# A change to a kernel

A Trainium2 kernel in raw Bass. Each change is traced through the code before it is run; then its result is given, and at the end why.

## The inputs

From the reference program:

~~~python
D_MODEL = 1024
BATCH = 1
SEQ = 256
DEPTH = 1
POOL_WINDOWS = (2, 4, 8, 16)
POOL_GROUPS = len(POOL_WINDOWS)
POOL_GROUP_W = 128
POOL_W = POOL_GROUPS * POOL_GROUP_W
GDN_HEADS = 8
GDN_DK = 128
GDN_DV = 128
GDN_W = GDN_HEADS * GDN_DK
GDN_CONV = 4
GDN_CHUNK = 64
N_BRANCH = 2
IN_SPLITS = (POOL_W,
             POOL_W + 3 * GDN_W,
             POOL_W + 4 * GDN_W,
             POOL_W + 4 * GDN_W + GDN_HEADS,
             POOL_W + 4 * GDN_W + 2 * GDN_HEADS)
IN_W = POOL_W + 4 * GDN_W + 2 * GDN_HEADS + N_BRANCH * D_MODEL
N_EXPERTS = 32
TOP_K = 4
EXPERT_HIDDEN = D_MODEL
SWIGLU_LIMIT = 7.0
SWIGLU_ALPHA = 1.702
MOE_BLOCK = 128
RMS_EPS = 1e-6
ADA_INIT_SCALE = 0.5
kernel_name = "hybrid_pool_gdn_moe_adaln"
_drawn_inputs = setup_inputs
def setup_inputs(seed: int = 0) -> dict:
    key = jax.random.key(seed)
    ks = jax.random.split(key, 26)
    L, D = DEPTH, D_MODEL
    nrm = lambda k, shape: jax.random.normal(k, shape, jnp.float32)
    fan = lambda k, shape, fan_in: nrm(k, shape) * fan_in ** -0.5
    dt = jnp.exp(jax.random.uniform(ks[11], (L, GDN_HEADS), jnp.float32,
                                    minval=math.log(1e-3), maxval=math.log(1e-1)))
    return {
        "x": nrm(ks[0], (BATCH, SEQ, D)),
        "c": nrm(ks[1], (BATCH, D)),
        "ada_w": fan(ks[2], (L, D, 6 * D), D) * ADA_INIT_SCALE,
        "ada_b": 0.01 * nrm(ks[3], (L, 6 * D)),
        "norm_mix_g": 1.0 + 0.05 * nrm(ks[4], (L, D)),
        "norm_ffn_g": 1.0 + 0.05 * nrm(ks[5], (L, D)),
        "w_in": fan(ks[6], (L, D, IN_W), D),
        "conv_w": fan(ks[7], (L, GDN_CONV, 3 * GDN_W), GDN_CONV),
        "pool_w": fan(ks[8], (L, POOL_GROUPS, POOL_GROUP_W, POOL_GROUP_W), POOL_GROUP_W),
        "pool_scale": 1.0 + 0.05 * nrm(ks[9], (L, POOL_W)),
        "a_log": jnp.log(jax.random.uniform(ks[10], (L, GDN_HEADS), jnp.float32, minval=1.0, maxval=16.0)),
        "dt_bias": dt + jnp.log(-jnp.expm1(-dt)),
        "gdn_norm_g": 1.0 + 0.05 * nrm(ks[12], (L, GDN_DV)),
        "w_pool_out": fan(ks[13], (L, POOL_W, D), POOL_W),
        "w_gdn_out": fan(ks[14], (L, GDN_W, D), GDN_W),
        "w_out": fan(ks[15], (L, D, D), D),
        "router_w": fan(ks[16], (L, D, N_EXPERTS), D),
        "router_b": 0.01 * nrm(ks[17], (L, N_EXPERTS)),
        "exp_w1": fan(ks[18], (L, N_EXPERTS, D, 2 * EXPERT_HIDDEN), D),
        "exp_b1": 0.01 * nrm(ks[19], (L, N_EXPERTS, 2 * EXPERT_HIDDEN)),
        "exp_w2": fan(ks[20], (L, N_EXPERTS, EXPERT_HIDDEN, D), EXPERT_HIDDEN),
        "exp_b2": 0.01 * nrm(ks[21], (L, N_EXPERTS, D)),
        "final_norm_g": 1.0 + 0.05 * nrm(ks[22], (D,)),
    }
def setup_inputs(seed=0):
    import zlib
    import numpy as np
    out = dict(_drawn_inputs(seed))
    spreads = {}
    factors = {'ada_b': 3.364,
     'norm_mix_g': 3.447,
     'pool_scale': 5.152,
     'a_log': 3.572,
     'gdn_norm_g': 7.455,
     'router_b': 49.232,
     'exp_b1': 64.0,
     'exp_b2': 64.0,
     'norm_ffn_g': 8.0}
    for name, (base, spread) in spreads.items():
        noise = np.random.default_rng([zlib.crc32(name.encode()), seed]).standard_normal(out[name].shape)
        drawn = base * np.exp(spread * noise) if base else spread * noise
        out[name] = __import__('jax').numpy.asarray(drawn.astype(out[name].dtype))
    for name, factor in factors.items():
        out[name] = (out[name] * factor).astype(out[name].dtype)
    return out
~~~

## The kernel

This version passes the check below. Parts that the changes do not touch are left out, as marked.

~~~python
from contextlib import ExitStack
import numpy as np
import concourse.bass as bass
from concourse import mybir
F32 = mybir.dt.float32
I32 = mybir.dt.int32
U32 = mybir.dt.uint32
ALU = mybir.AluOpType
ACT = mybir.ActivationFunctionType
AX = mybir.AxisListType
P = 128
D = 1024
S = 256
T = S // P
KC = D // P
HEADS = 8
HG = 4
HALF = P // 2
LEVELS = (2, 4, 8, 16, 32, 64)
WINDOWS = (2, 4, 8, 16)
POOL_W = 512
GDN_W = 1024
TAPS = 4
E = 32
TOPK = 4
SLOTS = 64
MAX_BLOCKS = E + TOPK * S // SLOTS
RING = 6
CW = 512
EPS = 1e-6
LIMIT = 7.0
ALPHA = 1.702
COL_POOL = 0
COL_QKV = POOL_W
COL_Z = COL_QKV + 3 * GDN_W
COL_BA = COL_Z + GDN_W
COL_GATE = COL_BA + 2 * HEADS
ROW_ADA_B = 0
ROW_C = 48
ROW_G1 = 56
ROW_G2 = 64
ROW_POOL = 72
ROW_GDN = 76
ROWS = 77
CONST = {}
# ... lines 46 to 52 left out
CONST_W = _at
# ... lines 54 to 57 left out
    def put(name, a):
        o, w = CONST[name]
        c[:, o:o + w] = a
# ... lines 61 to 81 left out
def program(nc, x, c, ada_w, ada_b, norm_mix_g, norm_ffn_g, w_in, conv_w, pool_w, pool_scale, a_log,
            dt_bias, gdn_norm_g, w_pool_out, w_gdn_out, w_out, router_w, router_b, exp_w1, exp_b1,
            exp_w2, exp_b2, final_norm_g, const, out):
    with ExitStack() as ctx:
        ctx.enter_context(nc.allow_non_contiguous_dma(reason="small parameter rows"))
        def sb(name, shape, dt=F32):
            return ctx.enter_context(nc.sbuf_tensor(name, shape, dt))
        def sem(name):
            return ctx.enter_context(nc.semaphore(name))
        ring = sb("ring", [P, RING, KC, CW])
        consts = sb("consts", [P, CONST_W])
        region_x = sb("region_x", [P, 2048])
        region_h = sb("region_h", [P, 2048])
        qkv = sb("qkv", [P, 24, S])
# ... lines 96 to 98 left out
        cols = sb("cols", [P, ROWS])
        conv_cols = sb("conv_cols", [P, TAPS, 24])
        mod = sb("mod", [P, 48])
        scale1 = sb("scale1", [P, KC])
        scale2 = sb("scale2", [P, KC])
        c_act = sb("c_act", [P, KC])
        rw = sb("rw", [P, KC, E])
        rb = sb("rb", [P, E])
        stat = sb("stat", [P, 2, 4])
# ... lines 108 to 110 left out
        small = sb("small", [P, 48])
        blocks_i = sb("blocks_i", [1, 2 * P + 1], I32)
        def const_tile(name):
            o, w = CONST[name]
            return consts[:, o:o + w]
        ident = const_tile("ident")
        ones = const_tile("ones")
        def over_heads(tile):
            return tile.unsqueeze(1).to_broadcast([P, HG, P])
        def per_head(a):
            return a.unsqueeze(2).to_broadcast([P, HG, P])
        xt = region_x[:, :].rearrange("p (t d) -> p t d", t=T)
        hT = region_h[:, :].rearrange("p (c s) -> p c s", c=KC)
# ... lines 124 to 132 left out
        wba = work[:, 8704:8832].rearrange("p (c n) -> p c n", c=KC)
        rows = work[:, 8832:8960]
        conv_rows = work[:, 8960:9088]
        ada_sum = region_z[:, :, :].rearrange("p (b a h) s -> p b a (h s)", b=2, a=2)
        def matrices(tensor, i):
            return tensor[:, i * 1024:(i + 1) * 1024].rearrange("p (t h n) -> p t h n", t=T, h=HG)
        decay = matrices(region_x, 0)
# ... lines 140 to 152 left out
        def take(n, parts=P):
            nonlocal m
            a = work[0:parts, m:m + n]
            m += n
            return a
# ... lines 158 to 191 left out
        bank = [ctx.enter_context(nc.psum_tensor(f"bank{i}", [P, 512], F32)) for i in range(8)]
        def pair(i):
            return bank[i][:, :].rearrange("p (a s) -> p a s", a=2)
        def quad(i):
            return bank[i][:, :].rearrange("p (h n) -> p h n", h=HG)
        const_in = sem("const_in")
        rows_in = sem("rows_in")
        x_in = sem("x_in")
        early_in = sem("early_in")
        b_in = sem("b_in")
        fin_in = sem("fin_in")
        out_done = sem("out_done")
        landed = [sem(f"landed{i}") for i in range(RING)]
        used = [sem(f"used{i}") for i in range(RING)]
        vec_chain = sem("vec_chain")
        pe_rows = sem("pe_rows")
        vec_cols = sem("vec_cols")
        act_c = sem("act_c")
        act_xsq = sem("act_xsq")
        act_xrms = sem("act_xrms")
        vec_xn = sem("vec_xn")
        pe_xT = sem("pe_xT")
        vec_adastep = sem("vec_adastep")
        vec_ada = sem("vec_ada")
        pe_ada = sem("pe_ada")
        vec_hT = sem("vec_hT")
# ... lines 218 to 322 left out
        vec_out = sem("vec_out")
        def cut(w, lo, n=CW):
            return w[0, :, lo:lo + n].rearrange("(c p) n -> p c n", p=P)
        def slot_as(i, c):
            return ring[:, i, :, :].rearrange("p c n -> p (c n)").rearrange("p (c n) -> p c n", c=c)
        chunks = [("ada", cut(ada_w, CW * i)) for i in range(4)]
        for i in range(6):
            chunks += [("qkv", cut(w_in, COL_QKV + CW * i)), ("ada2", cut(ada_w, CW * (4 + i)))]
        chunks += [("ada2", cut(ada_w, CW * 10)), ("pool", cut(w_in, COL_POOL)), ("ada2", cut(ada_w, CW * 11))]
# ... lines 332 to 334 left out
        chunks += [("gate1", cut(w_in, COL_GATE + D + CW * i)) for i in range(2)]
        chunks += [("gdn_out", cut(w_gdn_out, CW * i)) for i in range(2)]
        chunks += [("w_out", cut(w_out, CW * i)) for i in range(2)]
        chunk_no = {}
        for n, (kind, _) in enumerate(chunks):
            chunk_no.setdefault(kind, []).append(n)
        USES = len(chunks) // RING
# ... lines 342 to 344 left out
        def w_slot(n, j, k):
            return ring[:, n % RING, k, j * P:(j + 1) * P]
        block = ctx.enter_context(nc.Block())
        def further_blocks(eng, body):
            eng.wait_ge(vec_route, 1)
            count = eng.value_load(blocks_i[0:1, 2 * P:2 * P + 1], min_val=E, max_val=MAX_BLOCKS)
            with eng.Fori(1, count) as n:
                body(n)
            return count
        def at_least(eng, sem_, value):
            if not isinstance(value, int) or value > 0:
                eng.wait_ge(sem_, value)
        def expert_of(eng, n):
            return eng.value_load(blocks_i[0:1, bass.ds(n, 1)], min_val=0, max_val=E - 1)
        def start_of(eng, n):
            return eng.value_load(blocks_i[0:1, bass.ds(n + P, 1)], min_val=0, max_val=S - SLOTS)
        @block.sync
        def _(sp):
            sp.dma_start(rows[ROW_C:ROW_C + 8, :], c.rearrange("b (r n) -> (b r) n", n=P)).then_inc(rows_in, 16)
            sp.dma_start(rows[ROW_ADA_B:ROW_ADA_B + 48, :],
                         ada_b.rearrange("l (r n) -> (l r) n", n=P)).then_inc(rows_in, 16)
            sp.dma_start(consts[:, :], const).then_inc(const_in, 16)
            for t in range(T):
                sp.dma_start(xt[:, t, :], x[0, t * P:(t + 1) * P, :]).then_inc(x_in, 16)
            sp.wait_ge(rows_in, 16 * 10)
            for n, (kind, src) in enumerate(chunks):
                if n >= RING:
                    sp.wait_ge(used[n % RING], n // RING)
                dst = slot_as(n % RING, 4) if kind == "pool_out" else ring[:, n % RING, :, :]
                sp.dma_start(dst, src).then_inc(landed[n % RING], 16)
            def stream(n):
                e = 0 if isinstance(n, int) else expert_of(sp, n)
                for s in range(RING):
                    src = w1_dram[e, :, 2 * s:2 * s + 2, :] if s < 4 else w2_dram[e, s - 4]
                    sp.wait_ge(used[s], n + USES)
                    sp.dma_start(slot_as(s, 2), src).then_inc(landed[s], 16)
            stream(0)
            further_blocks(sp, stream)
            for t in range(T):
                sp.wait_ge(vec_out, t + 1)
                sp.dma_start(out[0, t * P:(t + 1) * P, :], fin[:, t, :]).then_inc(out_done, 16)
            sp.wait_ge(out_done, 16 * T)
        @block.gpsimd
        def _(pool):
            pool.dma_start(pw, pool_w[0].rearrange("g p n -> p g n")).then_inc(early_in, 16)
            pool.dma_start(wba, cut(w_in, COL_BA, 2 * HEADS)).then_inc(early_in, 16)
            pool.dma_start(small[:, 0:8], dt_bias[0].partition_broadcast(P)).then_inc(early_in, 16)
            pool.dma_start(small[:, 8:16], a_log[0].partition_broadcast(P)).then_inc(early_in, 16)
            pool.dma_start(rb[:, :], router_b[0].partition_broadcast(P)).then_inc(early_in, 16)
            pool.dma_start(rw[:, :, :], router_w[0].rearrange("(c p) n -> p c n", p=P)).then_inc(early_in, 16)
            for i in range(8):
                pool.wait_ge(act_silu, i + 1)
                src = qkv[:, 2 * i:2 * i + 2, :].rearrange("p a s -> p (a s)")
                nc.gpsimd.tensor_tensor(sq[:, i, :], src, src, ALU.mult).then_inc(pool_sq, 1)
            for g in range(2):
                for t in range(T):
                    b = 2 * g + t
                    pool.wait_ge(act_decay, b + 1)
                    nc.gpsimd.tensor_tensor(decay[:, t], decay[:, t], over_heads(const_tile("strict")), ALU.mult)
                    nc.gpsimd.tensor_tensor(decayT[:, t], decayT[:, t], over_heads(const_tile("causal")),
                                            ALU.mult).then_inc(pool_decay, 1)
                for t in range(T):
                    b = 2 * g + t
                    pool.wait_ge(vec_l, b + 1)
                    nc.gpsimd.tensor_tensor(inv[:, t], decay[:, t], over_heads(const_tile("off1")),
                                            ALU.mult).then_inc(pool_off, 1)
                    pool.wait_ge(vec_lT, b + 1)
                    nc.gpsimd.tensor_tensor(invT[:, t], lT[:, t], over_heads(const_tile("off1T")),
                                            ALU.mult).then_inc(pool_off, 1)
                for i, s in enumerate(LEVELS):
                    for t in range(T):
                        if i:
                            pool.wait_ge(pe_prod, 12 * g + 2 * (i - 1) + t + 1)
                        nc.gpsimd.tensor_tensor(off[:, t], lT[:, t], over_heads(const_tile(f"off{s}T")),
                                                ALU.mult).then_inc(pool_off, 1)
            pool.wait_ge(vec_w, 2)
            for b in range(4):
                pool.wait_ge(vec_o, b + 1)
                nc.gpsimd.tensor_tensor(o_sq[:, b, :], o_flat[:, b, :], o_flat[:, b, :], ALU.mult).then_inc(pool_osq, 1)
            for i in range(2):
                at = slice(i * SLOTS, i * SLOTS + E)
                pool.dma_start(b1_rows[at, :], exp_b1[0][:, i * D:(i + 1) * D]).then_inc(b_in, 16)
                pool.dma_start(b2_rows[at, :], exp_b2[0][:, i * 512:(i + 1) * 512]).then_inc(b_in, 16)
            pool.dma_start(fin_g, final_norm_g.partition_broadcast(P)).then_inc(fin_in, 16)
        @block.scalar
        def _(act):
            for j in range(TAPS):
                act.dma_start(conv_rows[24 * j:24 * j + 24, :],
                              conv_w[0, j, :].rearrange("(r n) -> r n", n=P)).then_inc(rows_in, 16)
            for row, src, n in ((ROW_G1, norm_mix_g, 8), (ROW_G2, norm_ffn_g, 8), (ROW_POOL, pool_scale, 4),
                                (ROW_GDN, gdn_norm_g, 1)):
                act.dma_start(rows[row:row + n, :], src.rearrange("l (r n) -> (l r) n", n=P)).then_inc(rows_in, 16)
            act.wait_ge(vec_cols, 1)
            nc.scalar.activation(c_act[:, :], cols[:, ROW_C:ROW_C + 8], ACT.Silu).then_inc(act_c, 1)
            act.wait_ge(x_in, 16 * T)
            for t in range(T):
                nc.scalar.activation(region_y[:, 4 * t:4 * t + 4, :].rearrange("p c s -> p (c s)"), xt[:, t, :],
                                     ACT.Square, accum_out=stat[:, 0, t:t + 1]).then_inc(act_xsq, 1)
            act.wait_ge(act_xsq, 2)
            act.wait_ge(vec_cols, 2)
            nc.scalar.activation(stat[:, 0, 2:4], stat[:, 0, 0:2], ACT.Sqrt, scale=1.0 / D,
                                 bias=small[:, 16:17]).then_inc(act_xrms, 1)
            for i in range(12):
                act.wait_ge(vec_conv, i + 1)
                a = qkv[:, 2 * i:2 * i + 2, :]
                nc.scalar.activation(a, a, ACT.Silu).then_inc(act_silu, 1)
            act.wait_ge(pe_ba, 1)
            act.wait_ge(vec_ba, 1)
            nc.scalar.activation(heads_in[:, BETA], bank[4][:, 0:32].rearrange("p (t n) -> p t n", t=T)[:, :, 0:8],
                                 ACT.Sigmoid).then_inc(act_ba, 1)
            for i in range(4):
                if i == 2:
                    act.wait_ge(vec_ba, 2)
                    nc.scalar.activation(heads_in[:, EMAG], heads_in[:, MAG], ACT.Exp, scale=-1.0)
                    nc.scalar.activation(small[:, 24:32], small[:, 8:16], ACT.Exp).then_inc(act_ba, 1)
                act.wait_ge(pe_pair, 14 + i + 1)
                nc.scalar.activation(region_y[:, 2 * i:2 * i + 2, :], pair((14 + i) % 4),
                                     ACT.Sigmoid).then_inc(act_pair, 1)
            act.wait_ge(pe_ssq, 1)
            nc.scalar.activation(norms, bank[4][0:2 * HEADS, 0:S], ACT.Sqrt, scale=const_tile("qscale")[0:2 * HEADS, :],
                                 bias=small[0:2 * HEADS, 17:18]).then_inc(act_norm, 1)
            act.wait_ge(vec_g, 2)
            nc.scalar.activation(heads_in[:, EG:KDF + 1], heads_in[:, EG:KDF + 1], ACT.Exp).then_inc(act_ba, 1)
            def z_copy(i):
                act.wait_ge(pe_z, i + 1)
                nc.scalar.activation(region_z[:, 2 * i:2 * i + 2, :], pair(7), ACT.Silu).then_inc(act_z, 1)
            def gate1_copy(i):
                act.wait_ge(pe_gate1, i + 1)
                nc.scalar.activation(gate1[:, 2 * i:2 * i + 2, :], pair(6 + i % 2), ACT.Sigmoid).then_inc(act_gate1, 1)
            for g in range(2):
                for t in range(T):
# ... lines 476 to 481 left out
                for i in range(len(LEVELS)):
                    for t in range(T):
                        act.wait_ge(pe_prod, 12 * g + 2 * i + t + 1)
                        nc.scalar.activation(prod[:, t], quad(3 * t + 1), ACT.Copy).then_inc(act_prod, 1)
                for t in range(T):
                    act.wait_ge(pe_uw, 2 * g + t + 1)
# ... lines 488 to 522 left out
            def gathered(m):
                act.wait_ge(pe_gather, m + 1)
                at_least(act, pe_xturn, m)
                nc.scalar.activation(x_nat, bank[3][:, :], ACT.Copy).then_inc(act_xnat, 1)
            def turned_x(m):
                act.wait_ge(pe_xturn, m + 1)
                nc.scalar.activation(xT.rearrange("p c a s -> p (c a s)"), bank[3][:, :], ACT.Copy).then_inc(act_xT, 1)
            def turned_act(n, b):
                act.wait_ge(pe_actT, 2 * n + b + 1)
                nc.scalar.activation(actT[:, b].rearrange("p c a s -> p (c a s)"), bank[b][:, 0:256],
                                     ACT.Copy).then_inc(act_actT, 1)
            def serve(n):
                for b in range(2):
                    act.wait_ge(vec_glu, 2 * n + b + 1)
                    at_least(act, vec_act, 2 * n + b - 1)
                    nc.scalar.activation(sig[:, b, :], glu[:, b, :], ACT.Sigmoid, scale=ALPHA).then_inc(act_sig, 1)
                gathered(n + 1)
                act.wait_ge(pe_selT, n + 1)
                nc.scalar.activation(wselT, bank[2][:, 0:T * P], ACT.Copy).then_inc(act_selT, 1)
                turned_act(n, 0)
                turned_x(n + 1)
                turned_act(n, 1)
# ... lines 545 to 548 left out
            for i in range(4):
                act.wait_ge(vec_fin, i + 1)
                nc.scalar.activation(fin_sq[:, i // 2, (i % 2) * 512:(i % 2 + 1) * 512],
                                     fin[:, i // 2, (i % 2) * 512:(i % 2 + 1) * 512], ACT.Square,
                                     accum_out=stat[:, 0, i:i + 1]).then_inc(act_fin, 1)
            for t in range(T):
                act.wait_ge(vec_rms, 2 * t + 1)
                nc.scalar.activation(stat[:, 1, t:t + 1], stat[:, 1, t:t + 1], ACT.Sqrt, scale=1.0 / D,
                                     bias=small[:, 16:17]).then_inc(act_rms, 1)
        @block.tensor
        def _(pe):
            def arrived(n):
                pe.wait_ge(landed[n % RING], 16 * (n // RING + 1))
            done_chunk = []
            def free_slot(n):
                done_chunk.append(n)
            def carry(mm):
                if done_chunk:
                    mm.then_inc(used[done_chunk.pop() % RING], 1)
            def project(out_ap, n, j, rhs, kc=KC, w=None):
                for k in range(kc):
                    mm = nc.tensor.matmul(out_ap, w(k) if w else w_slot(n, j, k), rhs[:, k, :],
                                          start=(k == 0), stop=(k == kc - 1))
                    if k == 0:
                        carry(mm)
                return mm
            pe.wait_ge(const_in, 16)
            pe.wait_ge(rows_in, 16 * 10)
            nc.tensor.transpose(bank[6][:, 0:ROWS], rows[0:ROWS, :], ident[0:ROWS, 0:ROWS])
            nc.tensor.transpose(bank[6][:, 128:128 + 96], conv_rows[0:96, :], ident[0:96, 0:96]).then_inc(pe_rows, 1)
            pe.wait_ge(vec_xn, 2)
            for f in range(KC):
                for t in range(T):
                    mm = nc.tensor.transpose(pair(f // 2)[:, f % 2, t * P:(t + 1) * P],
                                             xt[:, t, f * P:(f + 1) * P], ident)
            mm.then_inc(pe_xT, 1)
            def ada_columns(n, out_ap):
                pe.wait_ge(vec_ada, n + 1)
                slot = (chunk_no["ada"] + chunk_no["ada2"])[n] % RING
                for j in range(4):
                    mm = nc.tensor.matmul(out_ap[:, j:j + 1], ada_sum[:, n % 2, 0, j * P:(j + 1) * P],
                                          ones[:, 0:1], start=True, stop=True)
                    if j == 0:
                        mm.then_inc(used[slot], 1)
                mm.then_inc(pe_ada, 1)
            for n in range(4):
                ada_columns(n, bank[5][:, 4 * n:4 * n + 4])
            pe.wait_ge(vec_hT, 1)
            released = {}
            for i in range(12):
                released[i] = (vec_conv, i + 1)
# ... lines 600 to 603 left out
            def pair_of(i, n, j, rhs, kc=KC, w=None):
                if i >= 4:
                    pe.wait_ge(*released[i - 4])
                for a in range(2):
                    mm = project(pair(i % 4)[:, a, :], n, j + a, rhs, kc, w and (lambda k, a=a: w(k, a)))
                mm.then_inc(pe_pair, 1)
                return mm
            def ada2_columns(m):
                ada_columns(4 + m, bank[7][:, 4 * m:4 * m + 4])
            for i in range(12):
                n = chunk_no["qkv"][i // 2]
                arrived(n)
# ... lines 616 to 663 left out
            def pool_out_pair(i):
                pair_of(18 + i, n, 0, y_pool, 4, lambda k, a: wp[:, k, (2 * i + a) * P:(2 * i + a + 1) * P])
# ... lines 666 to 679 left out
            def z_pair(i):
                n = chunk_no["z"][i // 2]
                arrived(n)
                pe.wait_ge(*((act_z, i) if i else (vec_mod2, 1)))
                for a in range(2):
                    mm = project(pair(7)[:, a, :], n, 2 * (i % 2) + a, hT)
                mm.then_inc(pe_z, 1)
                if i % 2:
                    free_slot(n)
            def gate1_pair(i):
                n = chunk_no["gate1"][i // 2]
                arrived(n)
                if i == 1:
                    pe.wait_ge(act_z, 4)
                if i > 1:
                    pe.wait_ge(act_gate1, i - 1)
                for a in range(2):
                    mm = project(pair(6 + i % 2)[:, a, :], n, 2 * (i % 2) + a, hT)
                mm.then_inc(pe_gate1, 1)
                if i % 2:
                    free_slot(n)
# ... lines 701 to 794 left out
            def tail_pair(i, n, b, rhs):
                for a in range(2):
                    mm = project(pair(b)[:, a, :], n, 2 * (i % 2) + a, rhs)
                mm.then_inc(pe_tail, 1)
                if i % 2:
                    free_slot(n)
# ... lines 801 to 860 left out
                mm = nc.tensor.matmul(bank[5][:, t * E:(t + 1) * E], const_tile("before"), mask[:, t, :],
                                      start=True, stop=(t == 0))
# ... lines 863 to 868 left out
            def gather(m):
                pe.wait_ge(vec_sel, m + 1)
                at_least(pe, act_xT, m)
                for t in range(T):
                    for h in range(2):
                        mm = nc.tensor.matmul(bank[3][h * SLOTS:(h + 1) * SLOTS, :], sel[:, t, :],
                                              h2[:, t, h * 512:(h + 1) * 512], start=(t == 0), stop=(t == T - 1))
                mm.then_inc(pe_gather, 1)
            def turn_x(m):
                pe.wait_ge(act_xnat, m + 1)
                for c in range(4):
                    mm = nc.tensor.transpose(bank[3][:, c * P:(c + 1) * P], x_nat[:, c * P:(c + 1) * P], ident)
                mm.then_inc(pe_xturn, 1)
            def turn_act(n, b):
                pe.wait_ge(vec_act, 2 * n + b + 1)
                for c in range(2):
                    mm = nc.tensor.transpose(bank[b][:, c * P:(c + 1) * P], act_nat[:, b, c * P:(c + 1) * P], ident)
                mm.then_inc(pe_actT, 1)
            def bias(n):
                pe.wait_ge(act_xT, n + 1)
                pe.wait_ge(vec_onehot, n + 1)
                for h in range(2):
                    for b in range(2):
                        nc.tensor.matmul(bank[b][h * SLOTS:(h + 1) * SLOTS, :], onehot[b * SLOTS:b * SLOTS + E, :],
                                         b1_rows[b * SLOTS:b * SLOTS + E, h * 512:(h + 1) * 512],
                                         start=True, stop=False)
            def hidden(n, q, i, b):
                c = 2 * q + i
                for h in range(2):
                    lo = b * D + h * 512
                    mm = nc.tensor.matmul(bank[b][h * SLOTS:(h + 1) * SLOTS, :], xT[:, c % 4, c // 4, :],
                                          slot_as(q, 2)[:, i, lo:lo + 512], start=False, stop=(c == KC - 1))
                return mm
# ... lines 902 to 915 left out
            def w2_chunk(n, b):
                pe.wait_ge(act_actT, 2 * n + b + 1)
                pe.wait_ge(landed[4 + b], 16 * (n + USES + 1))
                for h in range(2):
                    for c in range(2):
                        for o in range(2):
                            lo = c * D + o * 512
                            mm = nc.tensor.matmul(bank[2][o * SLOTS:(o + 1) * SLOTS, :], actT[:, b, c, h, :],
                                                  slot_as(4 + b, 2)[:, h, lo:lo + 512],
                                                  start=(b + h + c == 0), stop=(b + h + c == 3))
                mm.then_inc(used[4 + b], 1)
            def combine(n, last=False):
                pe.wait_ge(vec_y, n + 1)
                pe.wait_ge(act_selT, n + 1)
                for t in range(T):
                    for h in range(2):
                        at = slice(h * SLOTS, (h + 1) * SLOTS)
                        mm = nc.tensor.matmul(bank[4 + 2 * t + h][:, :], wselT[at, t * P:(t + 1) * P], y_nat[at, :],
                                              start=False, stop=last, skip_group_check=True)
                    if last:
                        mm.then_inc(pe_moe, 1)
            def biases_out():
                pe.wait_ge(vec_route, 1)
                pe.wait_ge(vec_b2, 2)
                for t in range(T):
                    for h in range(2):
                        at = slice(h * SLOTS, h * SLOTS + E)
                        nc.tensor.matmul(bank[4 + 2 * t + h][:, :], gatewT[at, t * P:(t + 1) * P], b2_rows[at, :],
                                         start=True, stop=False, skip_group_check=True)
            def turn_sel(n):
                pe.wait_ge(vec_wsel, n + 1)
                for t in range(T):
                    mm = nc.tensor.transpose(bank[2][:, t * P:(t + 1) * P],
                                             wsel[:, t].rearrange("p a s -> p (a s)"), ident)
                mm.then_inc(pe_selT, 1)
            def finish_block(n):
                turn_sel(n)
                turn_act(n, 0)
                turn_x(n + 1)
                turn_act(n, 1)
                pe.wait_ge(act_selT, n + 1)
                w2_chunk(n, 0)
                w2_chunk(n, 1)
            def serve(n):
                bias(n)
                for q in range(4):
                    w1_chunk(n, q)
                gather(n + 1)
                combine(n - 1)
                finish_block(n)
# ... lines 966 to 968 left out
            nc.tensor.matmul(bank[6][:, 32:32 + E], blocks_row, const_tile("causal")[0:E, 0:E],
                             start=True, stop=True).then_inc(pe_ends, 1)
            turn_x(0)
            pe.wait_ge(b_in, 16 * 4)
# ... lines 973 to 991 left out
        def _(dve):
            chain = [0]
            def link(*steps):
                for ins in steps:
                    chain[0] += 1
                    ins.then_inc(vec_chain, 1)
                dve.wait_ge(vec_chain, chain[0])
            tt, ts, stt = nc.vector.tensor_tensor, nc.vector.tensor_scalar, nc.vector.scalar_tensor_tensor
            copy, recip = nc.vector.tensor_copy, nc.vector.reciprocal
            link(nc.vector.memset(small[:, 16:17], EPS))
            dve.wait_ge(const_in, 16)
            ts(small[:, 17:18], const_tile("qscale"), EPS, None, ALU.mult)
            dve.wait_ge(pe_rows, 1)
            copy(cols[:, :], bank[6][:, 0:ROWS]).then_inc(vec_cols, 1)
            copy(conv_cols[:, :, :], bank[6][:, 128:128 + 96].rearrange("p (j b) -> p j b", j=TAPS)).then_inc(vec_cols, 1)
            dve.wait_ge(vec_cols, 2)
            dve.wait_ge(act_xrms, 1)
            link(recip(stat[:, 0, 2:4], stat[:, 0, 2:4]))
            for t in range(T):
                ts(xt[:, t, :], xt[:, t, :], stat[:, 0, 2 + t:3 + t], None, ALU.mult).then_inc(vec_xn, 1)
            def ada_sums(n, place):
                dve.wait_ge(landed[place % RING], 16 * (place // RING + 1))
                if n > 1:
                    dve.wait_ge(pe_ada, n - 1)
                w = ring[:, place % RING, :, :]
                for k in range(KC):
                    half = ada_sum[:, n % 2, k % 2, :]
                    if k > 1:
                        dve.wait_ge(vec_adastep, KC * n + k - 1)
                        ins = stt(half, w[:, k, :], c_act[:, k:k + 1], half, ALU.mult, ALU.add)
                    else:
                        ins = ts(half, w[:, k, :], c_act[:, k:k + 1], None, ALU.mult)
                    ins.then_inc(vec_adastep, 1)
                dve.wait_ge(vec_adastep, KC * n + KC)
                tt(ada_sum[:, n % 2, 0, :], ada_sum[:, n % 2, 0, :], ada_sum[:, n % 2, 1, :], ALU.add)\
                    .then_inc(vec_ada, 1)
            dve.wait_ge(act_c, 1)
            for n in range(4):
                ada_sums(n, chunk_no["ada"][n])
            dve.wait_ge(pe_ada, 4)
            link(tt(mod[:, 0:16], bank[5][:, 0:16], cols[:, 0:16], ALU.add))
            link(stt(scale1[:, :], mod[:, 8:16], 1.0, cols[:, ROW_G1:ROW_G1 + 8], ALU.add, ALU.mult))
            dve.wait_ge(pe_xT, 1)
            for f in range(KC):
                ins = ts(hT[:, f, :], pair(f // 2)[:, f % 2, :], scale1[:, f:f + 1], mod[:, f:f + 1], ALU.mult, ALU.add)
            ins.then_inc(vec_hT, 1)
            for i in range(12):
                dve.wait_ge(pe_pair, i + 1)
                src = pair(i % 4)
# ... lines 1041 to 1053 left out
                    else:
                        steps[1].then_inc(vec_conv, 1)
                if i % 2:
                    ada_sums(4 + i // 2, chunk_no["ada2"][i // 2])
            for m in (6, 7):
                ada_sums(4 + m, chunk_no["ada2"][m])
            dve.wait_ge(pe_ba, 1)
            dve.wait_ge(early_in, 16 * 6)
            tt(heads_in[:, APLUS], bank[4][:, 0:32].rearrange("p (t n) -> p t n", t=T)[:, :, 8:16],
               small[:, 0:8].unsqueeze(1).to_broadcast([P, T, HEADS]), ALU.add).then_inc(vec_ba, 1)
            dve.wait_ge(vec_ba, 1)
            stt(heads_in[:, MAG], heads_in[:, APLUS], -1.0, heads_in[:, APLUS], ALU.mult, ALU.max).then_inc(vec_ba, 1)
            for i in range(2):
                dve.wait_ge(pe_pair, 12 + i + 1)
                copy(u_pool[:, 2 * i:2 * i + 2, :], pair(i)).then_inc(vec_pair, 1)
            dve.wait_ge(vec_pair, 2)
            src, held = u_pool, (pool_a, pool_b)
# ... lines 1071 to 1073 left out
                     copy(dst[:, i:4, 0:w], src[:, i:4, 0:w]))
                src = dst
            counts = const_tile("count").rearrange("p (g n) -> p g n", g=4)
            dve.wait_ge(const_in, 16)
            for i, w in enumerate(WINDOWS):
                src = held[i % 2]
                link(tt(pool_b[:, i, 0:16], src[:, i, 0:16], counts[:, i, :], ALU.mult),
# ... lines 1081 to 1099 left out
                ins = ts(y_pool[:, i, :], pair(4 + i // 2)[:, i % 2, :], cols[:, ROW_POOL + i:ROW_POOL + i + 1], None,
                         ALU.mult)
            ins.then_inc(vec_ypool, 1)
            dve.wait_ge(pe_ada, 12)
            link(tt(mod[:, 16:48], bank[7][:, 0:32], cols[:, 16:48], ALU.add))
            stt(scale2[:, :], mod[:, 32:40], 1.0, cols[:, ROW_G2:ROW_G2 + 8], ALU.add, ALU.mult).then_inc(vec_mod2, 1)
            dve.wait_ge(act_norm, 1)
            recip(norms, norms).then_inc(vec_rnorm, 1)
            for i in range(8):
                dve.wait_ge(pe_norm, i + 1)
                a = qkv[:, 2 * i:2 * i + 2, :]
                tt(a, a, pair(4 + i % 2), ALU.mult).then_inc(vec_norm, 1)
            for i in range(4):
                dve.wait_ge(pe_pair, 18 + i + 1)
                a = region_y[:, 2 * i:2 * i + 2, :]
                dve.wait_ge(act_pair, i + 1)
                tt(a, a, pair((18 + i) % 4), ALU.mult).then_inc(vec_pair, 1)
            dve.wait_ge(act_ba, 3)
            link(tt(heads_in[:, BEG], heads_in[:, BETA], heads_in[:, EG], ALU.mult))
            def squares(b):
                dve.wait_ge(pool_osq, b + 1)
                nc.vector.tensor_reduce(small[:, 32 + HG * b:32 + HG * (b + 1)],
                                        o_sq[:, b, :].rearrange("p (h n) -> p h n", h=HG),
                                        AX.X, ALU.add).then_inc(vec_ossq, 1)
            def norm_output(b):
                dve.wait_ge(act_orms, b + 1)
                rms = small[:, 32 + HG * b:32 + HG * (b + 1)]
                link(recip(rms, rms))
                a = o_flat[:, b, :].rearrange("p (h n) -> p h n", h=HG)
                tt(a, a, per_head(rms), ALU.mult).then_inc(vec_on, 1)
# ... lines 1130 to 1132 left out
                def head(what, t, h):
                    return heads_in[:, what, t, HG * g + h:HG * g + h + 1]
                lo, hi = slice(0, HALF), slice(HALF, P)
                def heads(what, t):
                    return per_head(heads_in[:, what, t, HG * g:HG * g + HG])
# ... lines 1138 to 1258 left out
            def select(e, start):
                for t in range(T):
                    ins = ts(sel[:, t, :], slots[:, bass.ds(start, SLOTS)],
                             slot_of[:, t, bass.ds(e, 1)], None, ALU.is_equal)
                ins.then_inc(vec_sel, 1)
            def mark(e):
                ts(onehot, ones[:, 0:SLOTS], const_tile("expert")[:, bass.ds(e, 1)], None, ALU.mult)\
                    .then_inc(vec_onehot, 1)
# ... lines 1267 to 1310 left out
            def gated(n, b):
                at_least(dve, vec_act, 2 * n + b - 1)
                src = bank[b][:, :].rearrange("p (i a) -> p a i", a=2)
                ts(glu[:, b, :], src[:, 0, :], LIMIT, None, ALU.min).then_inc(vec_glu, 1)
                ts(lin[:, b, :], src[:, 1, :], LIMIT, -LIMIT, ALU.min, ALU.max).then_inc(vec_lin, 1)
                dve.wait_ge(vec_lin, 4 * n + 2 * b + 1)
                stt(lin[:, b, :], lin[:, b, :], 1.0, glu[:, b, :], ALU.add, ALU.mult).then_inc(vec_lin, 1)
                dve.wait_ge(vec_lin, 4 * n + 2 * b + 2)
                dve.wait_ge(act_sig, 2 * n + b + 1)
                at_least(dve, pe_actT, 2 * n + b - 1)
                tt(act_nat[:, b, :].rearrange("q (c p) -> q p c", c=2), lin[:, b, :].rearrange("q (p c) -> q p c", c=2),
                   sig[:, b, :].rearrange("q (p c) -> q p c", c=2), ALU.mult).then_inc(vec_act, 1)
# ... lines 1323 to 1361 left out
_INS = ["x", "c", "ada_w", "ada_b", "norm_mix_g", "norm_ffn_g", "w_in", "conv_w", "pool_w", "pool_scale", "a_log",
        "dt_bias", "gdn_norm_g", "w_pool_out", "w_gdn_out", "w_out", "router_w", "router_b", "exp_w1", "exp_b1",
        "exp_w2", "exp_b2", "final_norm_g"]
_OUT = (1, S, D)
def kernel(**inputs):
# ... lines 1367 to 1372 left out
    for name in _INS:
        a = _np.ascontiguousarray(inputs[name])
        arrays[f"in_{name}_dram"] = a
        args.append(nc.dram_tensor(f"in_{name}_dram", a.shape, _mybir.dt.from_np(a.dtype), kind="ExternalInput").ap())
    arrays["in_const_dram"] = constants()
    args.append(nc.dram_tensor("in_const_dram", (P, CONST_W), _mybir.dt.float32, kind="ExternalInput").ap())
    args.append(nc.dram_tensor("out_0_dram", _OUT, _mybir.dt.float32, kind="ExternalOutput").ap())
# ... lines 1380 to 1383 left out
~~~

## The check

Each version is built for the chip and then run in the instruction-level simulator with its race detector on. The run must end, and the outputs must be finite and agree with the reference within bounds. A version can fail by a data race, a semaphore race, a deadlock, NaN or inf, wrong values, a read of memory that it has not written, or a refusal by the build. The simulator fills memory that was never written with NaN and refuses most reads of bytes that still belong to an earlier tile.

## Change 1, to the kernel above

~~~diff
--- before.py
+++ after.py
@@ -35,8 +35,8 @@
 COL_Z = COL_QKV + 3 * GDN_W
 COL_BA = COL_Z + GDN_W
 COL_GATE = COL_BA + 2 * HEADS
-ROW_ADA_B = 0
-ROW_C = 48
+ROW_C = 0
+ROW_ADA_B = 8
 ROW_G1 = 56
 ROW_G2 = 64
 ROW_POOL = 72
@@ -133,6 +133,7 @@
         wba = work[:, 8704:8832].rearrange("p (c n) -> p c n", c=KC)
         rows = work[:, 8832:8960]
         conv_rows = work[:, 8960:9088]
+        ada_row = qkv[:, 22:24, :].rearrange("p a s -> p (a s)")
         ada_sum = region_z[:, :, :].rearrange("p (b a h) s -> p b a (h s)", b=2, a=2)
         def matrices(tensor, i):
             return tensor[:, i * 1024:(i + 1) * 1024].rearrange("p (t h n) -> p t h n", t=T, h=HG)
@@ -196,6 +197,8 @@
             return bank[i][:, :].rearrange("p (h n) -> p h n", h=HG)
         const_in = sem("const_in")
         rows_in = sem("rows_in")
+        c_in = sem("c_in")
+        tables_in = sem("tables_in")
         x_in = sem("x_in")
         early_in = sem("early_in")
         b_in = sem("b_in")
@@ -204,8 +207,12 @@
         landed = [sem(f"landed{i}") for i in range(RING)]
         used = [sem(f"used{i}") for i in range(RING)]
         vec_chain = sem("vec_chain")
+        pe_c = sem("pe_c")
+        act_adarow = sem("act_adarow")
+        pe_adacol = sem("pe_adacol")
         pe_rows = sem("pe_rows")
         vec_cols = sem("vec_cols")
+        vec_eps = sem("vec_eps")
         act_c = sem("act_c")
         act_xsq = sem("act_xsq")
         act_xrms = sem("act_xrms")
@@ -325,7 +332,8 @@
             return w[0, :, lo:lo + n].rearrange("(c p) n -> p c n", p=P)
         def slot_as(i, c):
             return ring[:, i, :, :].rearrange("p c n -> p (c n)").rearrange("p (c n) -> p c n", c=c)
-        chunks = [("ada", cut(ada_w, CW * i)) for i in range(4)]
+        chunks = [("ada", ada_w[0, 2 * P * q:2 * P * (q + 1), 0:2 * D].rearrange("(c p) n -> p c n", p=P))
+                  for q in range(4)]
         for i in range(6):
             chunks += [("qkv", cut(w_in, COL_QKV + CW * i)), ("ada2", cut(ada_w, CW * (4 + i)))]
         chunks += [("ada2", cut(ada_w, CW * 10)), ("pool", cut(w_in, COL_POOL)), ("ada2", cut(ada_w, CW * 11))]
@@ -335,6 +343,7 @@
         chunks += [("gate1", cut(w_in, COL_GATE + D + CW * i)) for i in range(2)]
         chunks += [("gdn_out", cut(w_gdn_out, CW * i)) for i in range(2)]
         chunks += [("w_out", cut(w_out, CW * i)) for i in range(2)]
+        parts_of = {"ada": 2, "pool_out": 4}
         chunk_no = {}
         for n, (kind, _) in enumerate(chunks):
             chunk_no.setdefault(kind, []).append(n)
@@ -360,18 +369,19 @@
             return eng.value_load(blocks_i[0:1, bass.ds(n + P, 1)], min_val=0, max_val=S - SLOTS)
         @block.sync
         def _(sp):
-            sp.dma_start(rows[ROW_C:ROW_C + 8, :], c.rearrange("b (r n) -> (b r) n", n=P)).then_inc(rows_in, 16)
-            sp.dma_start(rows[ROW_ADA_B:ROW_ADA_B + 48, :],
-                         ada_b.rearrange("l (r n) -> (l r) n", n=P)).then_inc(rows_in, 16)
-            sp.dma_start(consts[:, :], const).then_inc(const_in, 16)
+            sp.dma_start(rows[ROW_C:ROW_C + 8, :], c.rearrange("b (r n) -> (b r) n", n=P)).then_inc(c_in, 16)
+            sp.dma_start(consts[:, 0:2 * P], const[:, 0:2 * P]).then_inc(const_in, 16)
             for t in range(T):
                 sp.dma_start(xt[:, t, :], x[0, t * P:(t + 1) * P, :]).then_inc(x_in, 16)
-            sp.wait_ge(rows_in, 16 * 10)
             for n, (kind, src) in enumerate(chunks):
                 if n >= RING:
                     sp.wait_ge(used[n % RING], n // RING)
-                dst = slot_as(n % RING, 4) if kind == "pool_out" else ring[:, n % RING, :, :]
+                dst = ring[:, n % RING, :, :]
+                if kind in parts_of:
+                    dst = slot_as(n % RING, parts_of[kind])
                 sp.dma_start(dst, src).then_inc(landed[n % RING], 16)
+                if n == RING - 1:
+                    sp.dma_start(consts[:, 2 * P:CONST_W], const[:, 2 * P:CONST_W]).then_inc(tables_in, 16)
             def stream(n):
                 e = 0 if isinstance(n, int) else expert_of(sp, n)
                 for s in range(RING):
@@ -428,22 +438,26 @@
             pool.dma_start(fin_g, final_norm_g.partition_broadcast(P)).then_inc(fin_in, 16)
         @block.scalar
         def _(act):
+            act.dma_start(rows[ROW_ADA_B:ROW_ADA_B + 48, :],
+                          ada_b.rearrange("l (r n) -> (l r) n", n=P)).then_inc(rows_in, 16)
             for j in range(TAPS):
                 act.dma_start(conv_rows[24 * j:24 * j + 24, :],
                               conv_w[0, j, :].rearrange("(r n) -> r n", n=P)).then_inc(rows_in, 16)
             for row, src, n in ((ROW_G1, norm_mix_g, 8), (ROW_G2, norm_ffn_g, 8), (ROW_POOL, pool_scale, 4),
                                 (ROW_GDN, gdn_norm_g, 1)):
                 act.dma_start(rows[row:row + n, :], src.rearrange("l (r n) -> (l r) n", n=P)).then_inc(rows_in, 16)
-            act.wait_ge(vec_cols, 1)
-            nc.scalar.activation(c_act[:, :], cols[:, ROW_C:ROW_C + 8], ACT.Silu).then_inc(act_c, 1)
+            act.wait_ge(pe_c, 1)
+            nc.scalar.activation(c_act[:, :], bank[7][:, 0:8], ACT.Silu).then_inc(act_c, 1)
             act.wait_ge(x_in, 16 * T)
             for t in range(T):
                 nc.scalar.activation(region_y[:, 4 * t:4 * t + 4, :].rearrange("p c s -> p (c s)"), xt[:, t, :],
                                      ACT.Square, accum_out=stat[:, 0, t:t + 1]).then_inc(act_xsq, 1)
             act.wait_ge(act_xsq, 2)
-            act.wait_ge(vec_cols, 2)
+            act.wait_ge(vec_eps, 1)
             nc.scalar.activation(stat[:, 0, 2:4], stat[:, 0, 0:2], ACT.Sqrt, scale=1.0 / D,
                                  bias=small[:, 16:17]).then_inc(act_xrms, 1)
+            act.wait_ge(used[3], 1)
+            nc.scalar.activation(ada_row, bank[5][:, :], ACT.Copy).then_inc(act_adarow, 1)
             for i in range(12):
                 act.wait_ge(vec_conv, i + 1)
                 a = qkv[:, 2 * i:2 * i + 2, :]
@@ -565,35 +579,57 @@
             def carry(mm):
                 if done_chunk:
                     mm.then_inc(used[done_chunk.pop() % RING], 1)
-            def project(out_ap, n, j, rhs, kc=KC, w=None):
+            def project(out_ap, n, j, rhs, kc=KC, w=None, each=None):
                 for k in range(kc):
+                    if each:
+                        pe.wait_ge(each, k + 1)
                     mm = nc.tensor.matmul(out_ap, w(k) if w else w_slot(n, j, k), rhs[:, k, :],
                                           start=(k == 0), stop=(k == kc - 1))
                     if k == 0:
                         carry(mm)
                 return mm
+            def ada_rows(q):
+                arrived(q)
+                w = slot_as(q % RING, 2)
+                for i in range(2):
+                    for j in range(4):
+                        mm = nc.tensor.matmul(bank[5][32 * j:32 * j + 32, :],
+                                              c_act[:, 2 * q + i:2 * q + i + 1].to_broadcast([P, 32]),
+                                              w[:, i, CW * j:CW * (j + 1)],
+                                              start=(q + i == 0), stop=(q == 3 and i == 1))
+                mm.then_inc(used[q % RING], 1)
             pe.wait_ge(const_in, 16)
-            pe.wait_ge(rows_in, 16 * 10)
-            nc.tensor.transpose(bank[6][:, 0:ROWS], rows[0:ROWS, :], ident[0:ROWS, 0:ROWS])
-            nc.tensor.transpose(bank[6][:, 128:128 + 96], conv_rows[0:96, :], ident[0:96, 0:96]).then_inc(pe_rows, 1)
+            pe.wait_ge(c_in, 16)
+            nc.tensor.transpose(bank[7][:, 0:8], rows[ROW_C:ROW_C + 8, :], ident[0:8, 0:8]).then_inc(pe_c, 1)
+            pe.wait_ge(act_c, 1)
+            ada_rows(0)
             pe.wait_ge(vec_xn, 2)
             for f in range(KC):
                 for t in range(T):
                     mm = nc.tensor.transpose(pair(f // 2)[:, f % 2, t * P:(t + 1) * P],
                                              xt[:, t, f * P:(f + 1) * P], ident)
             mm.then_inc(pe_xT, 1)
+            ada_rows(1)
+            ada_rows(2)
+            pe.wait_ge(rows_in, 16 * 9)
+            nc.tensor.transpose(bank[6][:, 0:ROWS], rows[0:ROWS, :], ident[0:ROWS, 0:ROWS])
+            nc.tensor.transpose(bank[6][:, 128:128 + 96], conv_rows[0:96, :], ident[0:96, 0:96]).then_inc(pe_rows, 1)
+            ada_rows(3)
+            pe.wait_ge(act_adarow, 1)
+            for m in range(16):
+                at = slice(32 * (m // 4), 32 * (m // 4) + 32)
+                mm = nc.tensor.matmul(bank[6][:, 256 + m:257 + m], ada_row[at, (m % 4) * P:(m % 4 + 1) * P],
+                                      ident[at, 32 * (m // 4):32 * (m // 4) + 1], start=True, stop=True)
+            mm.then_inc(pe_adacol, 1)
             def ada_columns(n, out_ap):
                 pe.wait_ge(vec_ada, n + 1)
-                slot = (chunk_no["ada"] + chunk_no["ada2"])[n] % RING
+                slot = chunk_no["ada2"][n] % RING
                 for j in range(4):
                     mm = nc.tensor.matmul(out_ap[:, j:j + 1], ada_sum[:, n % 2, 0, j * P:(j + 1) * P],
                                           ones[:, 0:1], start=True, stop=True)
                     if j == 0:
                         mm.then_inc(used[slot], 1)
                 mm.then_inc(pe_ada, 1)
-            for n in range(4):
-                ada_columns(n, bank[5][:, 4 * n:4 * n + 4])
-            pe.wait_ge(vec_hT, 1)
             released = {}
             for i in range(12):
                 released[i] = (vec_conv, i + 1)
@@ -604,12 +640,15 @@
             def pair_of(i, n, j, rhs, kc=KC, w=None):
                 if i >= 4:
                     pe.wait_ge(*released[i - 4])
+                elif i:
+                    pe.wait_ge(vec_hT, KC)
                 for a in range(2):
-                    mm = project(pair(i % 4)[:, a, :], n, j + a, rhs, kc, w and (lambda k, a=a: w(k, a)))
+                    mm = project(pair(i % 4)[:, a, :], n, j + a, rhs, kc, w and (lambda k, a=a: w(k, a)),
+                                 vec_hT if i + a == 0 else None)
                 mm.then_inc(pe_pair, 1)
                 return mm
             def ada2_columns(m):
-                ada_columns(4 + m, bank[7][:, 4 * m:4 * m + 4])
+                ada_columns(m, bank[7][:, 4 * m:4 * m + 4])
             for i in range(12):
                 n = chunk_no["qkv"][i // 2]
                 arrived(n)
@@ -998,17 +1037,15 @@
                 dve.wait_ge(vec_chain, chain[0])
             tt, ts, stt = nc.vector.tensor_tensor, nc.vector.tensor_scalar, nc.vector.scalar_tensor_tensor
             copy, recip = nc.vector.tensor_copy, nc.vector.reciprocal
-            link(nc.vector.memset(small[:, 16:17], EPS))
-            dve.wait_ge(const_in, 16)
-            ts(small[:, 17:18], const_tile("qscale"), EPS, None, ALU.mult)
+            nc.vector.memset(small[:, 16:17], EPS).then_inc(vec_eps, 1)
+            dve.wait_ge(act_xrms, 1)
+            link(recip(stat[:, 0, 2:4], stat[:, 0, 2:4]))
+            for t in range(T):
+                ts(xt[:, t, :], xt[:, t, :], stat[:, 0, 2 + t:3 + t], None, ALU.mult).then_inc(vec_xn, 1)
             dve.wait_ge(pe_rows, 1)
             copy(cols[:, :], bank[6][:, 0:ROWS]).then_inc(vec_cols, 1)
             copy(conv_cols[:, :, :], bank[6][:, 128:128 + 96].rearrange("p (j b) -> p j b", j=TAPS)).then_inc(vec_cols, 1)
             dve.wait_ge(vec_cols, 2)
-            dve.wait_ge(act_xrms, 1)
-            link(recip(stat[:, 0, 2:4], stat[:, 0, 2:4]))
-            for t in range(T):
-                ts(xt[:, t, :], xt[:, t, :], stat[:, 0, 2 + t:3 + t], None, ALU.mult).then_inc(vec_xn, 1)
             def ada_sums(n, place):
                 dve.wait_ge(landed[place % RING], 16 * (place // RING + 1))
                 if n > 1:
@@ -1025,16 +1062,13 @@
                 dve.wait_ge(vec_adastep, KC * n + KC)
                 tt(ada_sum[:, n % 2, 0, :], ada_sum[:, n % 2, 0, :], ada_sum[:, n % 2, 1, :], ALU.add)\
                     .then_inc(vec_ada, 1)
-            dve.wait_ge(act_c, 1)
-            for n in range(4):
-                ada_sums(n, chunk_no["ada"][n])
-            dve.wait_ge(pe_ada, 4)
-            link(tt(mod[:, 0:16], bank[5][:, 0:16], cols[:, 0:16], ALU.add))
+            dve.wait_ge(pe_adacol, 1)
+            link(tt(mod[:, 0:16], bank[6][:, 256:272], cols[:, ROW_ADA_B:ROW_ADA_B + 16], ALU.add))
             link(stt(scale1[:, :], mod[:, 8:16], 1.0, cols[:, ROW_G1:ROW_G1 + 8], ALU.add, ALU.mult))
             dve.wait_ge(pe_xT, 1)
             for f in range(KC):
                 ins = ts(hT[:, f, :], pair(f // 2)[:, f % 2, :], scale1[:, f:f + 1], mod[:, f:f + 1], ALU.mult, ALU.add)
-            ins.then_inc(vec_hT, 1)
+                ins.then_inc(vec_hT, 1)
             for i in range(12):
                 dve.wait_ge(pe_pair, i + 1)
                 src = pair(i % 4)
@@ -1054,9 +1088,9 @@
                     else:
                         steps[1].then_inc(vec_conv, 1)
                 if i % 2:
-                    ada_sums(4 + i // 2, chunk_no["ada2"][i // 2])
+                    ada_sums(i // 2, chunk_no["ada2"][i // 2])
             for m in (6, 7):
-                ada_sums(4 + m, chunk_no["ada2"][m])
+                ada_sums(m, chunk_no["ada2"][m])
             dve.wait_ge(pe_ba, 1)
             dve.wait_ge(early_in, 16 * 6)
             tt(heads_in[:, APLUS], bank[4][:, 0:32].rearrange("p (t n) -> p t n", t=T)[:, :, 8:16],
@@ -1074,7 +1108,8 @@
                      copy(dst[:, i:4, 0:w], src[:, i:4, 0:w]))
                 src = dst
             counts = const_tile("count").rearrange("p (g n) -> p g n", g=4)
-            dve.wait_ge(const_in, 16)
+            dve.wait_ge(tables_in, 16)
+            ts(small[:, 17:18], const_tile("qscale"), EPS, None, ALU.mult)
             for i, w in enumerate(WINDOWS):
                 src = held[i % 2]
                 link(tt(pool_b[:, i, 0:16], src[:, i, 0:16], counts[:, i, :], ALU.mult),
@@ -1100,8 +1135,8 @@
                 ins = ts(y_pool[:, i, :], pair(4 + i // 2)[:, i % 2, :], cols[:, ROW_POOL + i:ROW_POOL + i + 1], None,
                          ALU.mult)
             ins.then_inc(vec_ypool, 1)
-            dve.wait_ge(pe_ada, 12)
-            link(tt(mod[:, 16:48], bank[7][:, 0:32], cols[:, 16:48], ALU.add))
+            dve.wait_ge(pe_ada, 8)
+            link(tt(mod[:, 16:48], bank[7][:, 0:32], cols[:, ROW_ADA_B + 16:ROW_ADA_B + 48], ALU.add))
             stt(scale2[:, :], mod[:, 32:40], 1.0, cols[:, ROW_G2:ROW_G2 + 8], ALU.add, ALU.mult).then_inc(vec_mod2, 1)
             dve.wait_ge(act_norm, 1)
             recip(norms, norms).then_inc(vec_rnorm, 1)
~~~

### Trace

1. Hunks in order.
- `ROW_C` becomes 0, `ROW_ADA_B` becomes 8: rows of `rows`, columns of `cols`.
- New view `ada_row` = `qkv[:, 22:24, :]`, shape [128, 512].
- New semaphores `c_in`, `tables_in`, `pe_c`, `act_adarow`, `pe_adacol`, `vec_eps`.
- "ada" chunks become row bands of `ada_w`, shape [128, 2, 2048], landing in `slot_as(n, 2)` through `parts_of`.
- SP: `c` on `c_in`; `consts` split at column 256 (`const_in`, `tables_in`); `ada_b` load and `rows_in` wait removed.
- ACT: loads `ada_b`; Silu from `bank[7][:, 0:8]`; Sqrt waits `vec_eps`; copies `bank[5]` to `ada_row`.
- PE: `each` wait in `project`; `ada_rows` into `bank[5]`; transpose of `c` into `bank[7]`; 16 matmuls into `bank[6][:, 256:272]`; `ada_columns` renumbered.
- `pair_of`: new `vec_hT` waits.
- DVE: start reordered; `mod[:, 0:16]` from `bank[6]`; `vec_hT` per step; `ada_sums` renumbered; `qscale` step moved; `pe_ada` wait 12 becomes 8.

2. Counts. `rows_in`: 1 + 4 + 4 = 9 DMAs, PE waits `16 * 9`. `c_in` has one DMA. `ROW_ADA_B + 48` = 56 = `ROW_G1`, so rows do not overlap. The row transpose also reads rows 0..7, covered by PE's earlier `c_in` wait. `pe_ada`: eight `ada2_columns`, wait 8 matches. `vec_ada` runs 1..8 against `n + 1`. `vec_adastep` restarts at n = 0 and ends at 64. `vec_hT` reaches 8 = `KC`.

3. Ring. An "ada" source is 2 × 2048 = 4096 elements per partition, equal to `KC * CW`. `ada_rows(q)` increments `used[q]` once on its last matmul, q = 0..3. SP waits `used[0] >= 1` for chunk 6 up to `used[3] >= 1` for chunk 9. ACT's `wait_ge(used[3], 1)`: can a second increment meet it? The next one belongs to chunk 9, released after PE has passed `act_adarow`. It cannot come first.

4. `ada_rows` arithmetic. For q = 0, i = 0, j = 0..3 each matmul has `start=True` and writes partitions 32j..32j+31 of `bank[5]`. The Trainium skill, "PSUM — Partial Sum Buffer", states that a starting matmul clears bits only on the quadrants it writes, and that different column tiles may share a bank. The four groups are independent. Contraction index 2q + i runs 0..7 and matches rows 256q + 128i + p of `ada_w` and column 2q + i of `c_act`. The transposes in between write banks 0..3 and 6, which leaves bank 5's bits alone. The stationary operand is an SBUF broadcast [128, 32] with step 0; the Trainium skill does not say whether the build takes it, so this stays an open risk.

5. `ada_row`. ACT writes it after `used[3]`, attached to the last `bank[5]` matmul; matmuls complete in order. PE reads it after `act_adarow`. It overlaps `qkv` rows 22, 23, written for pair i = 11 after `pe_pair >= 12`, far behind `pe_adacol` on DVE. Those conv lines are left out. Value: column m = `ada_row[32(m//4), (m%4)*128 + p]`, feature 512(m//4) + 128(m%4) + p = 128m + p, the layout `mod[:, m]` needs.

6. The 16 matmuls, by hand. m = 0..3: operands on partitions 0..31, output `bank[6][:, 256..259]`, all 128 partitions. m = 4..7: partitions 32..63, columns 260..263. m = 8..11: partitions 64..95. m = 12..15: partitions 96..127, columns 268..271. The operands' start partition sets the row tile, so these are four row tiles, 0, 32, 64, 96, all legal positions. Every one writes `bank[6]` on all four quadrants. Does anything separate m = 3 from m = 4? The loop holds no wait; only `mm.then_inc(pe_adacol, 1)` follows it. The Trainium skill, "TensorE: Matmul & The Clock Gate", states that matmuls in distinct row groups run concurrently, starting a few nanoseconds apart. The PSUM page states that different row tiles may not access one bank together, that software must synchronise them, and that at one or two columns per matmul the sums come out silently wrong. Queue order does not close this: m = 3/4, 7/8 and 11/12 conflict on bank 6 on every run.

7. Bank 6 against DVE. PE transposes into `bank[6][:, 0:77]` and `[:, 128:224]` and raises `pe_rows`. DVE then runs `copy(cols[:, :], bank[6][:, 0:ROWS])` and the `conv_cols` copy, raising `vec_cols` to 2. PE next writes `bank[6][:, 256 + m]` after `pe.wait_ge(act_adarow, 1)`. Is that write ordered behind the copies? The chain into `act_adarow`: ACT waits `pe_c`, `x_in`, `act_xsq`, `vec_eps`, `used[3]`. `vec_eps` is DVE's first memset. `used[3]` comes from PE, whose only DVE wait so far is `vec_xn >= 2`, raised before the copies in the new DVE order. ACT's two `vec_cols` waits were removed in this diff, and the printed PE lines up to the 16 matmuls hold none. So DVE's reads and PE's writes of bank 6 are unordered. The columns differ, but a collision goes by bank and quadrant, and both sides span 128 partitions. In time DVE probably finishes first, since `ada_rows(3)` and the ACT copy lie between; no semaphore guarantees it.

8. Bank 7. ACT reads `bank[7][:, 0:8]` after `pe_c`; PE waits `act_c` before anything further, so `ada2_columns` writes come later. `c_act` read by DVE in `ada_sums` lost `wait_ge(act_c, 1)`, but DVE waits `pe_rows`, which PE raises after its `act_c` wait.

9. `vec_hT` waits. Pair 0 writes `bank[0]` at k = 0 after `vec_hT >= 1`, which covers only f = 0. DVE's f = 1 step reads `pair(0)[:, 1, :]`, also `bank[0]`, columns 256..511, while PE writes columns 0..255. The k = 0 matmul is not ordered with that read: a second PE-write against DVE-read conflict on one bank. From k = 1 on, `vec_hT >= 2` covers bank 0. Pairs 1..3 wait `vec_hT >= 8`.

10. Split constants. `ident` and `ones` must lie in columns 0..255; the layout lines are left out. `tables_in` is waited for only by DVE before the pooling step. ACT's `norms` Sqrt reads `qscale` and `small[:, 17:18]` after `pe_ssq`; whether that follows the moved `ts`, which carries no increment, depends on omitted PE lines.

11. Deadlock. PE needs `vec_xn`, which needs `act_xrms`, which needs `pe_c`, `x_in`, `vec_eps`; none waits on later PE work. `pe_adacol` needs `act_adarow`, which needs `used[3]`. No cycle forms.

12. Weighing. Counts and values hold. Three bank conflicts follow from printed lines: DVE's copies against the matmuls into bank 6 (step 7, missing order), the row tiles in bank 6 (step 6, certain on every schedule, met first of the certain ones), and pair 0 against the f = 1 read of bank 0 (step 9). A refusal of the broadcast operand would come earlier but is not shown. The version is expected to fail with a PSUM bank conflict, first in bank 6.

Verdict before the run: it fails with a data race (chance of passing: 22 in 100).

### Result

The version failed with a data race.

~~~text
PsumBankConflict: PSUM bank conflict (core 0): PE WRITE(bank6) and the earlier DVE READ(bank6) both use PSUM bank 6, partitions 0-31, and nothing orders them: the earlier instruction is DVE instruction #6 and engine PE is only synchronized with DVE instructions through #4.
Prior Instruction I-2289 : DVE TensorCopy out=[dt.float32@conv_cols_set:[[96, 128], [1, 96]]] in=[dt.float32@bank6_set+128:[[512, 128], [1, 96]]]  update:S[vec_cols]++1
Current Instruction I-631 :  PE Matmult wait:S[act_adarow]>=1 out=[dt.float32@bank6_set+256:[[512, 128], [1, 1]]] in=[dt.float32@consts_set:[[2306, 32], [1, 1]], dt.float32@qkv_set+5632:[[6144, 32], [1, 128]]] start_tensor_calc=True stop_tensor_calc=True tile_size=(32, 128) tile_position=(0, 0) 
~~~

## Trying a fix

Step 7 found it: PE's I-631, waiting only on `act_adarow`, writes `bank6` at column 256; DVE's #6, the `conv_cols` copy, still reads it, and PE knows DVE through #4. PE must wait for `vec_cols` 2. Steps 6 and 9 name unguarded `bank` sharing too; both are mended.

~~~diff
--- before.py
+++ after.py
@@ -583,5 +583,5 @@
                 for k in range(kc):
                     if each:
-                        pe.wait_ge(each, k + 1)
+                        pe.wait_ge(each, max(k + 1, 2))
                     mm = nc.tensor.matmul(out_ap, w(k) if w else w_slot(n, j, k), rhs[:, k, :],
                                           start=(k == 0), stop=(k == kc - 1))
@@ -617,8 +617,8 @@
             ada_rows(3)
             pe.wait_ge(act_adarow, 1)
+            pe.wait_ge(vec_cols, 2)
             for m in range(16):
-                at = slice(32 * (m // 4), 32 * (m // 4) + 32)
-                mm = nc.tensor.matmul(bank[6][:, 256 + m:257 + m], ada_row[at, (m % 4) * P:(m % 4 + 1) * P],
-                                      ident[at, 32 * (m // 4):32 * (m // 4) + 1], start=True, stop=True)
+                mm = nc.tensor.matmul(bank[6][:, 256 + m:257 + m], ada_row[:, (m % 4) * P:(m % 4 + 1) * P],
+                                      ident[:, 32 * (m // 4):32 * (m // 4) + 1], start=True, stop=True)
             mm.then_inc(pe_adacol, 1)
             def ada_columns(n, out_ap):
~~~

`vec_cols` reaches 2 without later PE work, so the wait cannot deadlock. With all 128 rows contracted, the one-hot column of `ident` still picks row 32(m//4), in one row tile. Waiting for two `vec_hT` steps covers both reads of `bank[0]`. The remaining risk is step 10: the moved `qscale` step, and uses of the late tables on left-out lines, may lack an order. It is likely carried by the pooling chain. Chance of passing: 77 in 100.

The patched version passed the check.

The run confirms that the three edits together pass; none was tested alone, and the patched version was not run on a chip. The patch cures the fault with one wait on the reader's own count. It gives up the overlap of pair 0's first matmul with DVE's second `hT` step. In the cause, "still reads it" is too strong: the message calls the read earlier and only unordered. The forecast's "likely" about the pooling chain guessed at left-out lines.

## Why change 1 failed

Two engines that access PSUM must be kept apart by bank and quadrant, so disjoint columns still conflict. A chip raises `PSUM_COLLISION` and can return wrong reads if the two overlap; whether they would is not run. Before the change, PE's next printed write to this bank came after `pe.wait_ge(vec_hT, 1)`, which DVE raised after `wait_ge(vec_cols, 2)`.

The trace in hindsight. Step 7 decided it: its chain from DVE stops at `vec_xn >= 2`.

Step 12 is false in calling the row-tile conflict "met first of the certain ones". The missing order of step 7 does not depend on timing and stops the run at m = 0; the first row-tile change is from m = 3 to m = 4.

Step 6's "on every run" and step 9's bank 0 conflict were not seen in a run; the patched version has neither. Step 4's doubt is settled for the build, which accepted the broadcast operand. Steps 5 and 10 rested on left-out lines; the patched version passed with those lines and the moved `qscale` step unchanged.

To carry over. When a change adds an access to a PSUM bank and quadrant that another engine uses, even in other columns, check that a chain of waits orders it after that engine's earlier accesses there; recheck this where engine prologues are reordered or waits dropped.
